# A change to a kernel

A Trainium2 kernel in raw Bass. Each change is traced through the code before it is run; then its result is given, and at the end why.

## The inputs

From the reference program:

~~~python
D_MODEL = 1024
BATCH = 1
SEQ = 512
DEPTH = 1
N_ATTN_HEADS = 8
ATTN_HEAD_DIM = 64
ATTN_WIDTH = N_ATTN_HEADS * ATTN_HEAD_DIM
MOBA_BLOCK = 256
MOBA_TOPK = 3
MOBA_QCHUNK = 64
ROPE_THETA = 10000.0
N_MLSTM_HEADS = 4
MLSTM_HEAD_DIM = 128
MLSTM_WIDTH = N_MLSTM_HEADS * MLSTM_HEAD_DIM
MLSTM_CHUNK = 64
MLSTM_CONV = 4
D_FF = 2816
FFN_CONV = 3
D_IN = 3 * ATTN_WIDTH + 4 * MLSTM_WIDTH + 2 * N_MLSTM_HEADS + 2 * D_MODEL
EPS = 1e-6
NEG = -1e30
kernel_name = "hybrid_moba_mlstm_convglu_block"
_drawn_inputs = setup_inputs
def setup_inputs(seed: int = 0) -> dict:
    key = jax.random.key(seed)
    ks = jax.random.split(key, 16)
    def nrm(k, shape, scale):
        return jax.random.normal(k, shape, jnp.float32) * scale
    x = nrm(ks[0], (BATCH, SEQ, D_MODEL), 1.0)
    positions = jnp.broadcast_to(jnp.arange(SEQ, dtype=jnp.int32), (BATCH, SEQ))
    return {
        "x": x,
        "positions": positions,
        "norm_mix_g": 1.0 + nrm(ks[1], (DEPTH, D_MODEL), 0.02),
        "w_in": nrm(ks[2], (DEPTH, D_MODEL, D_IN), D_MODEL ** -0.5),
        "conv_mlstm": nrm(ks[3], (DEPTH, MLSTM_CONV, 2 * MLSTM_WIDTH), MLSTM_CONV ** -0.5),
        "i_bias": nrm(ks[4], (DEPTH, N_MLSTM_HEADS), 0.1),
        "f_bias": 3.0 + nrm(ks[5], (DEPTH, N_MLSTM_HEADS), 0.5),
        "mlstm_norm_g": 1.0 + nrm(ks[6], (DEPTH, MLSTM_WIDTH), 0.02),
        "w_branch_attn": nrm(ks[7], (DEPTH, ATTN_WIDTH, D_MODEL), ATTN_WIDTH ** -0.5),
        "w_branch_mlstm": nrm(ks[8], (DEPTH, MLSTM_WIDTH, D_MODEL), MLSTM_WIDTH ** -0.5),
        "w_out": nrm(ks[9], (DEPTH, D_MODEL, D_MODEL), D_MODEL ** -0.5),
        "norm_ffn_g": 1.0 + nrm(ks[10], (DEPTH, D_MODEL), 0.02),
        "w_up": nrm(ks[11], (DEPTH, D_MODEL, 2 * D_FF), D_MODEL ** -0.5),
        "conv_ffn": nrm(ks[12], (DEPTH, FFN_CONV, 2 * D_FF), FFN_CONV ** -0.5),
        "w_down": nrm(ks[13], (DEPTH, D_FF, D_MODEL), D_FF ** -0.5),
        "norm_final_g": 1.0 + nrm(ks[14], (D_MODEL,), 0.02),
    }
def setup_inputs(seed=0):
    import zlib
    import numpy as np
    out = dict(_drawn_inputs(seed))
    spreads = {}
    factors = {'norm_mix_g': 4.526,
     'i_bias': 8.0,
     'mlstm_norm_g': 8.0,
     'norm_ffn_g': 4.043,
     'norm_final_g': 2.876}
    for name, (base, spread) in spreads.items():
        noise = np.random.default_rng([zlib.crc32(name.encode()), seed]).standard_normal(out[name].shape)
        drawn = base * np.exp(spread * noise) if base else spread * noise
        out[name] = __import__('jax').numpy.asarray(drawn.astype(out[name].dtype))
    for name, factor in factors.items():
        out[name] = (out[name] * factor).astype(out[name].dtype)
    return out
~~~

## The kernel

This version passes the check below. Parts that the changes do not touch are left out, as marked.

~~~python
from contextlib import ExitStack
import numpy as np
import concourse.bass as bass
from concourse import mybir
P = 128
F32 = mybir.dt.float32
F32R = mybir.dt.float32r
BF16 = mybir.dt.bfloat16
I32 = mybir.dt.int32
ALU = mybir.AluOpType
ACT = mybir.ActivationFunctionType
AX_X = mybir.AxisListType.X
SEQ, D = 512, 1024
NT = SEQ // P
KT = D // P
AH, AD = 8, 64
MH, MD = 4, 128
BW = 512
FF = 2816
NF = FF // P
GROUP = (12, 10)
EPS = 1e-6
NEG = -1e30
COL_IF = 7 * BW
COL_GA = COL_IF + 2 * MH
COL_GM = COL_GA + D
LOAD = 2048
TWO_PI = 6.283185307179586
ROUND = 1.5 * 2.0 ** 23
U_QA, U_KA, U_VA, U_QM, U_KM, U_VM, U_OM, U_GA0, U_GM0, U_GA1, U_B0, U_GM1, U_B1, U_O0, U_O1 = range(15)
N_UP = (2 * (U_O1 + 1), 2 * (U_O1 + 1) + GROUP[0] + GROUP[0] // 2)
N_DOWN = (N_UP[0] + GROUP[0], N_UP[1] + GROUP[1])
# ... lines 33 to 36 left out
def split_12bit(value, parts):
    out = []
    for _ in range(parts):
        e = int(np.floor(np.log2(abs(value)))) - 11
        q = round(value / 2.0 ** e) * 2.0 ** e
        out.append(q)
        value -= q
    return out
# ... lines 45 to 103 left out
        first = g * GROUP[0]
# ... lines 105 to 111 left out
def build(nc, x, positions, norm_mix_g, w_in, conv_mlstm, i_bias, f_bias, mlstm_norm_g, w_branch_attn,
# ... lines 113 to 116 left out
    w_in2 = w_in[0].rearrange("(k p) c -> p k c", p=P)
# ... lines 118 to 123 left out
    with ctx:
        base = [-(-nc.sbuf_base // 64) * 64]
        ctx.enter_context(nc.sbuf_tensor("arena", [P, (nc.sbuf_usable_end - base[0] - 64) // 4], F32))
# ... lines 127 to 131 left out
        def place(name, shape, dt, at):
            return nc.alloc_sbuf_tensor_at(name, shape, dt, offset=at)
        raw = place("w_raw", [P, 2, LOAD], F32, region(16384))
        w_hi = place("w_hi", [P, 4, LOAD], F32R, region(32768))
        w_lo = place("w_lo", [P, 4, LOAD], F32R, region(32768))
        at_h = region(32768)
        hT_hi = place("hT_hi", [P, KT, SEQ], F32R, at_h)
        hT_lo = place("hT_lo", [P, KT, SEQ], F32R, at_h + 16384)
# ... lines 140 to 142 left out
        x_sb = place("x_sb", [P, NT, D], F32, at_x)
# ... lines 144 to 150 left out
        at_a = region(16384)
        qT = place("qT", [P, 4, SEQ], F32, at_a)
        kT = place("kT", [P, 4, SEQ], F32, at_a + 8192)
        hmT_hi = place("hmT_hi", [P, 4, SEQ], F32R, at_a)
# ... lines 155 to 161 stand in the diff
        at_c = region(16384)
        rp = place("rp", [P, 2, 2, BW], F32, at_c)
        qr = place("qr", [P, 2, BW], F32, at_c + 8192)
        cosT = place("cosT", [P, NT, 32], F32, at_c + 12288)
# ... lines 166 to 171 left out
        trig = place("trig", [P, 8, P], F32, at_d)
# ... lines 173 to 176 left out
        wif_hi = place("wif_hi", [P, KT, P], F32R, at_e)
        wif_lo = place("wif_lo", [P, KT, P], F32R, at_e + 4096)
# ... lines 179 to 182 left out
        act_hi = place("act_hi", [P, GROUP[0], SEQ], F32R, at_b)
        act_lo = place("act_lo", [P, GROUP[0], SEQ], F32R, at_b + GROUP[0] * SEQ * 4)
# ... lines 185 to 193 left out
        ident = small("ident", [P, P], F32)
# ... lines 195 to 202 left out
        par_b = small("par_b", [P, 88], F32)
        wif_raw = small("wif_raw", [P, KT, 8], F32)
        stg_a = place("stg_a", [96, P], F32, at_d + 4096)
        stg_b = place("stg_b", [88, P], F32, at_d + 4608)
        pos_i = small("pos_i", [P, NT], I32)
        pos_f = small("pos_f", [P, NT], F32)
        invf = small("invf", [P, 32], F32)
        bias_if = small("bias_if", [36, 1], F32)
        ss = small("ss", [P, 16], F32)
        var = small("var", [P, 4], F32)
        seed_i = small("seed_i", [P, 4], I32)
        rstd = small("rstd", [P, 4], F32)
# ... lines 215 to 230 left out
        ps = ctx.enter_context(nc.psum_tensor("ps", [P, 8, 512], F32))
        def sem(name):
            return ctx.enter_context(nc.semaphore(name))
        bank_full = [sem(f"bank_full{b}") for b in range(8)]
        bank_free = [sem(f"bank_free{b}") for b in range(8)]
        raw_loaded = [sem(f"raw_loaded{i}") for i in range(2)]
# ... lines 237 to 248 stand in the diff
        max_ready, pv_done, tok_ready, at_hi_ready, atT_ready = (
            sem("max_ready"), sem("pv_done"), sem("tok_ready"), sem("at_hi_ready"), sem("atT_ready"))
        conv_tap, conv_tanh, conv_done = sem("conv_tap"), sem("conv_tanh"), sem("conv_done")
        ones_col = sem("ones_col")
        o_tanh, o_ready = sem("o_tanh"), sem("o_ready")
        em_ready, decay_ready, hm_raw, hm_sq, hm_ready = (
            sem("em_ready"), sem("decay_ready"), sem("hm_raw"), sem("hm_sq"), sem("hm_ready"))
        hm_hi_ready, hmT_ready = sem("hm_hi_ready"), sem("hmT_ready")
        m32_ready, mrg_hi_ready, mrg_ready = sem("m32_ready"), sem("mrg_hi_ready"), sem("mrg_ready")
        glu_tap, glu_silu, glu_prod, glu_hi, act_ready = (
            sem("glu_tap"), sem("glu_silu"), sem("glu_prod"), sem("glu_hi"), sem("act_ready"))
        down_used = sem("down_used")
        final_sq, out_ready = sem("final_sq"), sem("out_ready")
        dve_step, act_step, pool_step = sem("dve_step"), sem("act_step"), sem("pool_step")
        def wait_full(eng, tag):
            bank, _, full = plan[tag]
            eng.wait_ge(bank_full[bank], full)
# ... lines 266 to 268 left out
        def wait_bank(eng, tag):
            bank, k, _ = plan[tag]
            if k:
                eng.wait_ge(bank_free[bank], k)
        def B(tag):
            return ps[:, plan[tag][0], :]
        def fullsem(tag):
            return bank_full[plan[tag][0]]
        def freesem(tag):
            return bank_free[plan[tag][0]]
        class Steps:
# ... lines 280 to 285 left out
            def link(self, ins):
                self.eng.wait_ge(self.s, self.mark(ins))
        UNIT_LAST = {}
        for u in range(U_GA1 + 1):
            UNIT_LAST[u] = ("block", 4 * u + 3)
        UNIT_LAST[U_B0], UNIT_LAST[U_GM1], UNIT_LAST[U_B1] = ("y", 3, 1), ("gate", 3), ("y", 7, 1)
        UNIT_LAST[U_O0], UNIT_LAST[U_O1] = ("out", 3, 0), ("out", 3, 1)
        def wait_slot(eng, n):
# ... lines 294 to 299 stand in the diff
            for g in range(2):
                if N_UP[g] <= m < N_DOWN[g]:
                    wait_full(eng, ("up", g * GROUP[0] + m - N_UP[g], 1))
                    return
                last = N_DOWN[g] + GROUP[g] // 2 - 1
                if N_DOWN[g] <= m < last:
                    eng.wait_ge(down_used, (GROUP[0] // 2 - 1) * g + m - N_DOWN[g] + 1)
# ... lines 307 to 312 left out
        def _(sp):
            def load(n, parts, wait=True):
                if n >= 2 and wait:
                    sp.wait_ge(lo_ready, n - 1)
                for k, (src, shape) in enumerate(parts):
                    dst = raw[:, n % 2, k * 1024:(k + 1) * 1024].rearrange("p (k c) -> p k c", k=shape)
                    sp.dma_start(dst, src).then_inc(raw_loaded[n % 2], 16)
            def rect(w, k0, c0, cols):
                k = 1024 // cols
                return [(w[:, k0 + i * k:k0 + (i + 1) * k, c0:c0 + cols], k) for i in range(2)]
            def unit(u, w, c0):
                for half in range(2):
# ... lines 325 to 333 stand in the diff
            unit(U_GM0, w_in2, COL_GM)
            unit(U_GA1, w_in2, COL_GA + BW)
            load(2 * U_B0, rect(w_ba, 0, 0, BW))
            load(2 * U_B0 + 1, rect(w_bm, 0, 0, BW))
# ... lines 338 to 342 left out
            for g in range(2):
                with sp.Fori(0, GROUP[g] // 2) as it:
                    for j in range(2):
# ... lines 346 to 348 left out
                        for s in range(2):
                            dst = raw[:, n % 2, s * 1024:(s + 1) * 1024].rearrange("p (k c) -> p k c", k=KT)
                            sp.dma_start(dst, w_up2[:, :, bass.ds(col + s * FF, P)]).then_inc(raw_loaded[n % 2], 16)
# ... lines 352 to 354 left out
            for t in range(NT):
                sp.wait_ge(out_ready, t + 1)
                sp.dma_start(out_v[:, t, :], out_sb[:, t, :]).then_inc(out_stored, 16)
            sp.wait_ge(out_stored, 16 * NT)
# ... lines 359 to 369 stand in the diff
            steps.link(pool.tensor_copy(ident_b[:, :], ident[:, :]))
            steps.link(pool.affine_select(out=mask_ts[:, :], in_=mask_ts[:, :], compare_op=ALU.is_ge, fill=NEG,
                                          base=0, pattern=[[-1, P]], channel_multiplier=1))
# ... lines 373 to 378 stand in the diff
            pool.dma_start(x2[:, :, :], x_v).then_inc(x_again, 16)
            wait_full(pool, ("up", NF - 1, 1))
            pool.dma_start(gF[:, :], norm_final_g.partition_broadcast(P)).then_inc(gf_loaded, 16)
        @block.scalar
        def _(act):
# ... lines 384 to 399 stand in the diff
                act.activation(w_hi[:, n % 4, :], raw[:, n % 2, :], ACT.Copy).then_inc(hi_ready, 1)
            def norm_square(stage, t):
                if stage == 1:
                    act.wait_ge(x_loaded[t], 16)
                    src = x_sb
                else:
# ... lines 406 to 414 stand in the diff
                    wait_freed(act, (f"norm{stage}", t, j))
                    act.activation(hT_hi[:, 4 * j:4 * j + 4, t * P:(t + 1) * P], h32[:, t % 2, j, :, :],
# ... lines 417 to 428 stand in the diff
            act.wait_ge(wif_zeroed, 1)
            act.activation(wif_hi[:, :, 0:4], wif_raw[:, :, 0:4], ACT.Copy)
            act.activation(wif_hi[:, :, 32:36], wif_raw[:, :, 4:8], ACT.Copy).then_inc(wif_hi_ready, 1)
            act.wait_ge(angles_ready, 1)
            act.activation(cosT[:, :, :], trig[:, 1, :].rearrange("p (t c) -> p t c", t=NT), ACT.Sin, scale=TWO_PI)
            act.activation(sinT[:, :, 0, :], trig[:, 0, :].rearrange("p (t c) -> p t c", t=NT), ACT.Sin, scale=-TWO_PI)
            act.activation(sinT[:, :, 1, :], trig[:, 0, :].rearrange("p (t c) -> p t c", t=NT), ACT.Sin,
                           scale=TWO_PI).then_inc(trig_ready, 1)
# ... lines 437 to 552 left out
            def merge_hi(n):
                act.wait_ge(m32_ready, n + 1)
                dst = (mrg_hi0, mrg_hi1)[n // 4]
                act.activation(dst[:, n % 4, :], prob[:, n % 2, :], ACT.Copy, scale=0.5).then_inc(mrg_hi_ready, 1)
# ... lines 557 to 560 left out
            for m in range(4):
                wait_full(act, ("gate", m))
                if m == 0:
                    act.wait_ge(m32_ready, 4)
# ... lines 565 to 581 stand in the diff
            def glu(g, f, n, bank_at, it):
                f0 = g * GROUP[0]
                for s in range(2):
                    bank, _, full = plan[("up", f, s)]
                    act.wait_ge(bank_full[bank], 2 * it + full)
                    if s == 1:
                        pass
                    act.activation(cv[:, f % 2, s, :], ps[:, bank, :], ACT.Copy,
                                   scale=tap_f(2, 4 * it + (f + NF * s))).then_inc(glu_tap, 1)
# ... lines 591 to 601 left out
            for g in range(2):
                f0, n0 = g * GROUP[0], N_UP[g]
                first = 0
                if g == 0:
                    for j in range(4):
                        glu(g, f0 + j, n0 + j, None, 0)
                    first = 4
                loops = (GROUP[g] - first) // 4
# ... lines 610 to 623 left out
        def _(dve):
            steps = Steps(dve, dve_step)
            link, mark = steps.link, steps.mark
            def split_lo(n):
                dve.wait_ge(hi_ready, n + 1)
                dve.tensor_tensor(w_lo[:, n % 4, :], raw[:, n % 2, :], w_hi[:, n % 4, :].bitcast(F32),
                                  ALU.subtract).then_inc(lo_ready, 1)
            def rsqrt(sums, count, cols):
                v, y, t = var[:, 0:cols], rstd[:, 0:cols], newt[:, 0:cols]
                link(dve.tensor_scalar(v, sums, 1.0 / count, EPS, ALU.mult, ALU.add))
                link(dve.tensor_scalar(seed_i[:, 0:cols], v.bitcast(I32), 1, None, ALU.logical_shift_right))
                link(dve.tensor_scalar(y.bitcast(I32), seed_i[:, 0:cols], -1.0, float(0x5F3759DF), ALU.mult, ALU.add))
                for _ in range(3):
# ... lines 637 to 654 stand in the diff
            def norm_lo(stage, t):
                for j in range(2):
                    dve.wait_ge(h_hi_ready, 8 * (stage - 1) + 2 * t + j + 1)
# ... lines 658 to 708 stand in the diff
                              ALU.subtract).then_inc(wif_ready, 1)
            split_lo(2)
            split_lo(3)
            dve.wait_ge(trig_ready, 1)
            def rope(c):
                t, tag, b = c % NT, ("block", c), c % 2
                wait_full(dve, tag)
                src = B(tag).rearrange("p (h s c) -> p h s c", h=AH, s=2)
# ... lines 717 to 721 left out
                for s in range(2):
                    sb = sinT[:, t, s, :].unsqueeze(1).to_broadcast([P, AH, 32])
                    ins = dve.tensor_tensor(m2[:, :, s, :], src[:, :, 1 - s, :], sb, ALU.mult)
# ... lines 725 to 773 left out
            def decay_mask(i):
# ... lines 775 to 780 left out
                ins = dve.tensor_tensor(em[:, 0, :].rearrange("p (h t) -> p h t", h=MH),
# ... lines 782 to 810 left out
            def mlstm_norm(i):
# ... lines 812 to 814 left out
                for h in range(MH):
                    sl = slice(h * P, (h + 1) * P)
                    ins = dve.scalar_tensor_tensor(em[:, 1, sl], em[:, 1, sl], rstd[:, h:h + 1], o_sig[:, i, sl],
# ... lines 818 to 829 left out
            for c in range(NBLK):
# ... lines 831 to 835 left out
                if 12 <= c < 20:
# ... lines 837 to 839 left out
                    for sh in (1, 2, 3):
                        ins = dve.scalar_tensor_tensor(a[:, sh:], B(tag)[:, 0:SEQ - sh], tap_m(3 - sh, m), a[:, sh:],
# ... lines 842 to 880 left out
            def merge(n):
                ga = (gate_a0, gate_a1)[n // 4][:, n % 4, :]
                if n == 0:
                    wait_freed(dve, ("block", 39))
                if n == 4:
                    wait_freed(dve, ("gate", 3))
                for s, gt in ((0, ga), (1, gate_m[:, n % 4, :])):
                    tag = ("y", n, s)
                    wait_full(dve, tag)
                    dst = (prob, probT)[s][:, n % 2, :]
                    dve.scalar_tensor_tensor(dst, gt, 1.0, B(tag), ALU.add, ALU.mult).then_inc(freesem(tag), 1)
                wait_freed(dve, ("y", n, 0))
                wait_freed(dve, ("y", n, 1))
                dve.tensor_tensor(prob[:, n % 2, :], prob[:, n % 2, :], probT[:, n % 2, :], ALU.add).then_inc(m32_ready, 1)
                dve.wait_ge(mrg_hi_ready, n + 1)
                hi, lo = ((mrg_hi0, mrg_lo0), (mrg_hi1, mrg_lo1))[n // 4]
                dve.scalar_tensor_tensor(lo[:, n % 4, :], prob[:, n % 2, :], 0.5, hi[:, n % 4, :].bitcast(F32),
                                         ALU.mult, ALU.subtract).then_inc(mrg_ready, 1)
            for n in range(4):
                merge(n)
            split_lo(2 * U_B0 + 4)
# ... lines 902 to 936 stand in the diff
            split_lo(2 * U_O1 + 5)
            def glu(g, f, n, it, step):
                f0 = g * GROUP[0]
                banks = [plan[("up", f, s)] for s in range(2)]
                for sh in (1, 2):
                    for s in range(2):
# ... lines 943 to 947 left out
                        ins = dve.scalar_tensor_tensor(a[:, sh:], ps[:, banks[s][0], 0:SEQ - sh],
# ... lines 949 to 959 left out
                sl = bass.ds(4 * it + (f - f0), 1)
                dve.tensor_tensor(act_lo[:, sl, :], sil[:, f % 2:f % 2 + 1, :], act_hi[:, sl, :].bitcast(F32),
                                  ALU.subtract).then_inc(act_ready, 1)
            for g in range(2):
                f0, n0 = g * GROUP[0], N_UP[g]
                first = 0
                if g == 0:
# ... lines 967 to 969 left out
                    first = 4
                loops = (GROUP[g] - first) // 4
                with dve.Fori(0, loops) as it:
                    for j in range(4):
                        glu(g, f0 + first + j, n0 + first + j, it, 8 * it + (steps.n + 2 * j))
                steps.n += 8 * loops
# ... lines 976 to 982 stand in the diff
                    for n in range(2):
                        tag = ("down", g, t, n)
                        wait_full(dve, tag)
                        sl = x2[:, t, n * 512:(n + 1) * 512]
                        if g == 1:
                            wait_freed(dve, ("down", 0, t, n))
                        else:
                            wait_freed(dve, ("out", t, n))
                        dve.tensor_tensor(sl, B(tag), sl, ALU.add).then_inc(freesem(tag), 1)
                    if g == 1:
                        dve.wait_ge(final_sq, t + 1)
                        rsqrt(ss[:, t:t + 1], D, 1)
                        if t == 0:
# ... lines 996 to 1001 stand in the diff
                pe.matmul(dst, l_hi, r_hi, start=start, stop=False)
                pe.matmul(dst, l_hi, r_lo, start=False, stop=False)
                return pe.matmul(dst, l_lo, r_hi, start=False, stop=stop)
            def wslice(n, cols):
                k = LOAD // cols
                return [w[:, n % 4, :].rearrange("p (k c) -> p k c", k=k) for w in (w_hi, w_lo)]
            def token_block(tag, u, t, src=None):
                wait_bank(pe, tag)
                for k in range(KT):
# ... lines 1011 to 1016 stand in the diff
                        lh, ll = hT_hi[:, k, sl], hT_lo[:, k, sl]
                    else:
                        lh, ll = src(k, t)
                    ins = mm3(B(tag), lh, ll, wh[:, k % 4, :], wl[:, k % 4, :], k == 0, k == KT - 1)
                ins.then_inc(fullsem(tag), 1)
            def feature_block(tag, u, m):
                wait_bank(pe, tag)
                for k in range(KT):
                    n = 2 * u + k // 4
                    if k % 4 == 0:
                        pe.wait_ge(lo_ready, n + 1)
                    wh, wl = wslice(n, 512)
                    sl = slice(m * P, (m + 1) * P)
                    ins = mm3(B(tag), wh[:, k % 4, sl], wl[:, k % 4, sl], hT_hi[:, k, :], hT_lo[:, k, :],
# ... lines 1031 to 1046 stand in the diff
            pe.wait_ge(consts, 2)
            def score(g):
                i, hp = g // 4, g % 4
                n = (i + 1) * P
# ... lines 1051 to 1122 left out
            def m_T(i):
# ... lines 1124 to 1126 left out
                for k in range(4):
                    ins = pe.transpose(B(tag)[:, k * P:(k + 1) * P], em[:, 1, k * P:(k + 1) * P], ident[:, :])
                ins.then_inc(fullsem(tag), 1)
            for c in range(NBLK):
# ... lines 1131 to 1144 stand in the diff
                    if c == 1:
                        pe.wait_ge(params_ready, 2)
                    pe.wait_ge(rope_done, c)
                    for k in range(4):
                        ins = pe.transpose(B(rt)[:, k * P:(k + 1) * P], qr[:, (c - 1) % 2, k * P:(k + 1) * P], ident[:, :])
                    ins.then_inc(fullsem(rt), 1)
# ... lines 1151 to 1185 left out
            def branches(u, n):
                m = n % 4
                for s, (src_hi, src_lo) in enumerate(((atT_hi, atT_lo), (hmT_hi, hmT_lo))):
# ... lines 1189 to 1196 left out
                    wh, wl = wslice(2 * u + s, 512)
                    sl = slice(m * P, (m + 1) * P)
                    for k in range(4):
                        ins = mm3(B(tag), wh[:, k, sl], wl[:, k, sl], src_hi[:, k, :], src_lo[:, k, :], k == 0, k == 3)
                    ins.then_inc(fullsem(tag), 1)
# ... lines 1202 to 1204 left out
                feature_block(("gate", m), U_GM1, m)
            for n in range(4, 8):
                branches(U_B1, n)
            def merged(k, t):
# ... lines 1209 to 1222 stand in the diff
                    bank, k0, _ = plan[("up", f, s)]
                    pe.wait_ge(bank_free[bank], 2 * it + k0)
                    wh, wl = [w[:, n % 4, s * 1024:(s + 1) * 1024].rearrange("p (k c) -> p k c", k=KT) for w in (w_hi, w_lo)]
                    for k in range(KT):
# ... lines 1227 to 1261 stand in the diff
    import numpy as _np
    import concourse.bacc as _bacc
    from concourse import mybir as _mybir
    from concourse.bass_utils import run_bass_kernel_spmd as _run
# ... lines 1266 to 1273 left out
    args.append(nc.dram_tensor("inv_freq", freq.shape, _mybir.dt.float32, kind="ExternalInput").ap())
# ... lines 1275 to 1278 left out
~~~

## The check

Each version is built for the chip and then run in the instruction-level simulator with its race detector on. The run must end, and the outputs must be finite and agree with the reference within bounds. A version can fail by a data race, a semaphore race, a deadlock, NaN or inf, wrong values, a read of memory that it has not written, or a refusal by the build. The simulator fills memory that was never written with NaN and refuses most reads of bytes that still belong to an earlier tile.

## Change 1, to the kernel above

~~~diff
--- before.py
+++ after.py
@@ -155,7 +155,8 @@
         hmT_lo = place("hmT_lo", [P, 4, SEQ], F32R, at_a + 8192)
         x2 = place("x2", [P, NT, D], F32, at_a)
         at_b = region(16384)
-        xs = place("xs", [P, 2, D], F32, at_b)
+        sq = place("sq", [P, D], F32, at_b)
+        diag = place("diag", [P, NT, P], F32, at_b + 4096)
         h32 = place("h32", [P, 2, 2, 4, P], F32, at_b + 8192)
         atT_hi = place("atT_hi", [P, 4, SEQ], F32R, at_b)
         atT_lo = place("atT_lo", [P, 4, SEQ], F32R, at_b + 8192)
@@ -237,12 +238,13 @@
         hi_ready, lo_ready = sem("hi_ready"), sem("lo_ready")
         x_loaded = [sem(f"x_loaded{t}") for t in range(NT)]
         x_again = sem("x_again")
-        params_loaded, pos_loaded, wif_loaded = sem("params_loaded"), sem("pos_loaded"), sem("wif_loaded")
+        params_loaded, rest_loaded = sem("params_loaded"), sem("rest_loaded")
+        pos_loaded, wif_loaded = sem("pos_loaded"), sem("wif_loaded")
         gf_loaded, out_stored = sem("gf_loaded"), sem("out_stored")
         consts = sem("consts")
         wif_zeroed, wif_hi_ready, wif_ready = sem("wif_zeroed"), sem("wif_hi_ready"), sem("wif_ready")
         stage_T, params_ready = sem("stage_T"), sem("params_ready")
-        sumsq_ready, xs_ready, h_hi_ready, hT_ready = sem("sumsq_ready"), sem("xs_ready"), sem("h_hi_ready"), sem("hT_ready")
+        sumsq_ready, diag_ready, h_hi_ready, hT_ready = sem("sumsq_ready"), sem("diag_ready"), sem("h_hi_ready"), sem("hT_ready")
         angles_ready, trig_ready = sem("angles_ready"), sem("trig_ready")
         rope_done = sem("rope_done")
         f_row, f_abs, f_ln, rows_ready, expm_ready = sem("f_row"), sem("f_abs"), sem("f_ln"), sem("rows_ready"), sem("expm_ready")
@@ -294,6 +296,9 @@
             m = n - 4
             if m < 0:
                 return
+            if m in (2 * U_B0, 2 * U_B1):
+                wait_full(eng, ("y", 3 if m == 2 * U_B0 else 7, 0))
+                return
             if m < N_UP[0]:
                 wait_full(eng, UNIT_LAST[m // 2])
                 return
@@ -325,9 +330,10 @@
                     load(2 * u + half, rect(w, 4 * half, c0, BW))
             sp.dma_start(x_sb[:, 0, :], x_v[:, 0, :]).then_inc(x_loaded[0], 16)
             load(0, rect(w_in2, 0, 0, BW))
-            load(1, rect(w_in2, 4, 0, BW))
             for t in range(1, NT):
                 sp.dma_start(x_sb[:, t, :], x_v[:, t, :]).then_inc(x_loaded[t], 16)
+                if t == 1:
+                    load(1, rect(w_in2, 4, 0, BW))
             for u in range(U_KA, U_OM + 1):
                 unit(u, w_in2, u * BW)
             unit(U_GA0, w_in2, COL_GA)
@@ -359,11 +365,21 @@
         @block.gpsimd
         def _(pool):
             steps = Steps(pool, pool_step)
-            pool.memset(wif_hi[:, :, :].bitcast(F32), 0.0)
-            pool.memset(wif_lo[:, :, :].bitcast(F32), 0.0).then_inc(wif_zeroed, 1)
             steps.link(pool.memset(ident[:, :], 0.0))
             pool.affine_select(out=ident[:, :], in_=ident[:, :], compare_op=ALU.not_equal, fill=1.0, base=0,
                                pattern=[[-1, P]], channel_multiplier=1).then_inc(consts, 1)
+            pool.dma_start(stg_a[16:48, :], conv_mlstm[0].rearrange("j (c p) -> (j c) p", p=P)).then_inc(rest_loaded, 16)
+            pool.dma_start(stg_a[48:52, :], mlstm_norm_g[0].rearrange("(k p) -> k p", p=P)).then_inc(rest_loaded, 16)
+            pool.dma_start(stg_a[52:96, :], conv_ffn[0, 2].rearrange("(c p) -> c p", p=P)).then_inc(rest_loaded, 16)
+            pool.dma_start(stg_b[:, :], conv_ffn[0, 0:2].rearrange("j (c p) -> (j c) p", p=P)).then_inc(rest_loaded, 16)
+            pool.dma_start(pos_i[:, :], positions.rearrange("o (t p) -> p (o t)", p=P),
+                           allow_slow_non_contiguous=True).then_inc(pos_loaded, 16)
+            pool.dma_start(invf[:, :], inv_freq[0].partition_broadcast(P)).then_inc(pos_loaded, 16)
+            pool.dma_start(bias_if[0:4, :], i_bias.rearrange("o h -> h o")).then_inc(pos_loaded, 16)
+            pool.dma_start(bias_if[32:36, :], f_bias.rearrange("o h -> h o")).then_inc(pos_loaded, 16)
+            pool.dma_start(wif_raw[:, :, :], w_in2[:, :, COL_IF:COL_IF + 8]).then_inc(wif_loaded, 16)
+            pool.memset(wif_hi[:, :, :].bitcast(F32), 0.0)
+            pool.memset(wif_lo[:, :, :].bitcast(F32), 0.0).then_inc(wif_zeroed, 1)
             pool.memset(mask_ts[:, :], 0.0)
             pool.memset(mask_st[:, :], 0.0)
             pool.wait_ge(consts, 1)
@@ -373,6 +389,35 @@
             steps.link(pool.affine_select(out=mask_st[:, :], in_=mask_st[:, :], compare_op=ALU.is_ge, fill=NEG,
                                           base=0, pattern=[[1, P]], channel_multiplier=-1))
             pool.memset(ones_r[:, :], 1.0).then_inc(consts, 1)
+            ang, a_hi, a_lo, acc, t0, t1 = (trig[:, s, :] for s in (2, 3, 4, 0, 5, 6))
+            pool.wait_ge(pos_loaded, 64)
+            steps.link(pool.tensor_copy(pos_f[:, :], pos_i[:, :]))
+            steps.link(pool.tensor_tensor(ang.rearrange("p (t c) -> p t c", t=NT),
+                                   pos_f[:, :].unsqueeze(2).to_broadcast([P, NT, 32]),
+                                   invf[:, :].unsqueeze(1).to_broadcast([P, NT, 32]), ALU.mult))
+            steps.link(pool.tensor_scalar(t0, ang, 4097.0, None, ALU.mult))
+            steps.link(pool.tensor_tensor(t1, t0, ang, ALU.subtract))
+            steps.link(pool.tensor_tensor(a_hi, t0, t1, ALU.subtract))
+            steps.link(pool.tensor_tensor(a_lo, ang, a_hi, ALU.subtract))
+            c1, c2, c3, c4 = split_12bit(1.0 / TWO_PI, 4)
+            steps.link(pool.tensor_scalar(acc, a_hi, c4, None, ALU.mult))
+            for part, c in ((a_lo, c3), (a_hi, c3), (a_lo, c2)):
+                steps.link(pool.tensor_scalar(t0, part, c, None, ALU.mult))
+                steps.link(pool.tensor_tensor(acc, acc, t0, ALU.add))
+            for part, c in ((a_lo, c1), (a_hi, c2), (a_hi, c1)):
+                steps.link(pool.tensor_scalar(t0, part, c, None, ALU.mult))
+                steps.link(pool.tensor_scalar(t1, t0, ROUND, -ROUND, ALU.add, ALU.add))
+                steps.link(pool.tensor_tensor(t0, t0, t1, ALU.subtract))
+                steps.link(pool.tensor_tensor(acc, acc, t0, ALU.add))
+            for dst, shift in ((trig[:, 1, :], 0.25), (acc, 0.0)):
+                steps.link(pool.tensor_scalar(t0, acc, shift, None, ALU.add))
+                steps.link(pool.tensor_scalar(t1, t0, ROUND, -ROUND, ALU.add, ALU.add))
+                steps.link(pool.tensor_tensor(t0, t0, t1, ALU.subtract))
+                ins = pool.tensor_scalar(dst, t0, -0.4999999, 0.4999999, ALU.max, ALU.min)
+                if shift:
+                    steps.link(ins)
+                else:
+                    ins.then_inc(angles_ready, 1)
             pool.wait_ge(conv_done, 8)
             pool.memset(vm[:, :, :, MD:MD + 1], 1.0).then_inc(ones_col, 1)
             wait_full(pool, ("y", 7, 1))
@@ -384,16 +429,6 @@
             steps = Steps(act, act_step)
             act.dma_start(stg_a[0:8, :], norm_mix_g[0].rearrange("(k p) -> k p", p=P)).then_inc(params_loaded, 16)
             act.dma_start(stg_a[8:16, :], norm_ffn_g[0].rearrange("(k p) -> k p", p=P)).then_inc(params_loaded, 16)
-            act.dma_start(stg_a[16:48, :], conv_mlstm[0].rearrange("j (c p) -> (j c) p", p=P)).then_inc(params_loaded, 16)
-            act.dma_start(stg_a[48:52, :], mlstm_norm_g[0].rearrange("(k p) -> k p", p=P)).then_inc(params_loaded, 16)
-            act.dma_start(stg_a[52:96, :], conv_ffn[0, 2].rearrange("(c p) -> c p", p=P)).then_inc(params_loaded, 16)
-            act.dma_start(stg_b[:, :], conv_ffn[0, 0:2].rearrange("j (c p) -> (j c) p", p=P)).then_inc(params_loaded, 16)
-            act.dma_start(pos_i[:, :], positions.rearrange("o (t p) -> p (o t)", p=P),
-                          allow_slow_non_contiguous=True).then_inc(pos_loaded, 16)
-            act.dma_start(invf[:, :], inv_freq[0].partition_broadcast(P)).then_inc(pos_loaded, 16)
-            act.dma_start(bias_if[0:4, :], i_bias.rearrange("o h -> h o")).then_inc(pos_loaded, 16)
-            act.dma_start(bias_if[32:36, :], f_bias.rearrange("o h -> h o")).then_inc(pos_loaded, 16)
-            act.dma_start(wif_raw[:, :, :], w_in2[:, :, COL_IF:COL_IF + 8]).then_inc(wif_loaded, 16)
             def split_hi(n):
                 act.wait_ge(raw_loaded[n % 2], 32 * (n // 2 + 1))
                 wait_slot(act, n)
@@ -406,9 +441,9 @@
                     wait_freed(act, ("out", t, 0))
                     wait_freed(act, ("out", t, 1))
                     src = x2
-                if t >= 2:
-                    wait_full(act, (f"norm{stage}", t - 2, 1))
-                act.activation(xs[:, t % 2, :], src[:, t, :], ACT.Square,
+                if t or stage == 2:
+                    act.wait_ge(sumsq_ready, 4 * (stage - 1) + t)
+                act.activation(sq[:, :], src[:, t, :], ACT.Square,
                                accum_out=ss[:, t:t + 1]).then_inc(sumsq_ready, 1)
             def norm_hi(stage, t):
                 for j in range(2):
@@ -417,12 +452,12 @@
                                    ACT.Copy).then_inc(h_hi_ready, 1)
             norm_square(1, 0)
             split_hi(0)
+            norm_square(1, 1)
             norm_hi(1, 0)
+            norm_square(1, 2)
+            norm_square(1, 3)
             split_hi(1)
-            norm_square(1, 1)
-            norm_square(1, 2)
             norm_hi(1, 1)
-            norm_square(1, 3)
             norm_hi(1, 2)
             norm_hi(1, 3)
             act.wait_ge(wif_loaded, 16)
@@ -565,17 +600,17 @@
                 act.activation(gate_m[:, m, :], B(("gate", m)), ACT.Tanh, scale=0.5).then_inc(freesem(("gate", m)), 1)
             split_hi(2 * U_GM1 + 4)
             split_hi(2 * U_GM1 + 5)
-            for n in range(4, 8):
-                if n == 7:
-                    split_hi(2 * U_B1 + 4)
-                    split_hi(2 * U_B1 + 5)
+            for n in range(4, 7):
                 merge_hi(n)
+            split_hi(2 * U_B1 + 4)
+            merge_hi(7)
+            split_hi(2 * U_B1 + 5)
             for t in range(NT - 1):
                 norm_square(2, t)
                 norm_hi(2, t)
             split_hi(2 * U_O0 + 4)
+            norm_square(2, 3)
             split_hi(2 * U_O0 + 5)
-            norm_square(2, 3)
             norm_hi(2, 3)
             split_hi(2 * U_O1 + 4)
             split_hi(2 * U_O1 + 5)
@@ -637,18 +672,19 @@
                     link(dve.scalar_tensor_tensor(t, y, -0.5, y, ALU.mult, ALU.mult))
                     link(dve.tensor_tensor(t, t, v, ALU.mult))
                     link(dve.scalar_tensor_tensor(y, t, 1.5, y, ALU.add, ALU.mult))
-            def norm_scale(stage, t):
-                src = x_sb if stage == 1 else x2
-                dve.wait_ge(sumsq_ready, 4 * (stage - 1) + t + 1)
-                rsqrt(ss[:, t:t + 1], D, 1)
-                dve.tensor_scalar(xs[:, t % 2, :], src[:, t, :], rstd[:, 0:1], None, ALU.mult).then_inc(xs_ready, 1)
+            def norm_diag(stage, first, count):
+                dve.wait_ge(sumsq_ready, 4 * (stage - 1) + first + count)
+                rsqrt(ss[:, first:first + count], D, count)
+                for i in range(count):
+                    dve.tensor_scalar(diag[:, first + i, :], ident[:, :], rstd[:, i:i + 1], None,
+                                      ALU.mult).then_inc(diag_ready, 1)
             def norm_gain(stage, t):
                 gT = g1T if stage == 1 else g2T
                 for j in range(2):
                     tag = (f"norm{stage}", t, j)
                     wait_full(dve, tag)
                     if stage == 1 and t == 0 and j == 0:
-                        dve.wait_ge(params_ready, 2)
+                        dve.wait_ge(params_ready, 1)
                     dve.tensor_tensor(h32[:, t % 2, j, :, :], B(tag).rearrange("p (k t) -> p k t", k=4),
                                       gT[:, 4 * j:4 * j + 4].unsqueeze(2).to_broadcast([P, 4, P]),
                                       ALU.mult).then_inc(freesem(tag), 1)
@@ -658,51 +694,22 @@
                     sl = slice(t * P, (t + 1) * P)
                     dve.tensor_tensor(hT_lo[:, 4 * j:4 * j + 4, sl], h32[:, t % 2, j, :, :],
                                       hT_hi[:, 4 * j:4 * j + 4, sl].bitcast(F32), ALU.subtract).then_inc(hT_ready, 1)
+            dve.wait_ge(consts, 1)
+            norm_diag(1, 0, 1)
             dve.wait_ge(stage_T, 1)
             dve.tensor_copy(par_a[:, :], ps[:, 6, 0:96]).then_inc(params_ready, 1)
-            dve.tensor_copy(par_b[:, :], ps[:, 6, 96:184]).then_inc(params_ready, 1)
-            norm_scale(1, 0)
             norm_gain(1, 0)
             split_lo(0)
             norm_lo(1, 0)
-            norm_scale(1, 1)
+            norm_diag(1, 1, 3)
             split_lo(1)
             norm_gain(1, 1)
-            norm_scale(1, 2)
             norm_lo(1, 1)
             norm_gain(1, 2)
-            norm_scale(1, 3)
             norm_lo(1, 2)
+            dve.tensor_copy(par_b[:, :], ps[:, 6, 96:184]).then_inc(params_ready, 1)
             norm_gain(1, 3)
             norm_lo(1, 3)
-            ang, a_hi, a_lo, acc, t0, t1 = (trig[:, s, :] for s in (2, 3, 4, 0, 5, 6))
-            dve.wait_ge(pos_loaded, 64)
-            link(dve.tensor_copy(pos_f[:, :], pos_i[:, :]))
-            link(dve.tensor_tensor(ang.rearrange("p (t c) -> p t c", t=NT),
-                                   pos_f[:, :].unsqueeze(2).to_broadcast([P, NT, 32]),
-                                   invf[:, :].unsqueeze(1).to_broadcast([P, NT, 32]), ALU.mult))
-            link(dve.scalar_tensor_tensor(t0, ang, 4097.0, ang, ALU.mult, ALU.subtract))
-            link(dve.scalar_tensor_tensor(a_hi, ang, 4097.0, t0, ALU.mult, ALU.subtract))
-            link(dve.tensor_tensor(a_lo, ang, a_hi, ALU.subtract))
-            c1, c2, c3, c4 = split_12bit(1.0 / TWO_PI, 4)
-            link(dve.tensor_scalar(acc, a_hi, c4, None, ALU.mult))
-            link(dve.scalar_tensor_tensor(acc, a_lo, c3, acc, ALU.mult, ALU.add))
-            link(dve.scalar_tensor_tensor(acc, a_hi, c3, acc, ALU.mult, ALU.add))
-            link(dve.scalar_tensor_tensor(acc, a_lo, c2, acc, ALU.mult, ALU.add))
-            for part, c in ((a_lo, c1), (a_hi, c2), (a_hi, c1)):
-                link(dve.tensor_scalar(t0, part, c, None, ALU.mult))
-                link(dve.tensor_scalar(t1, t0, ROUND, -ROUND, ALU.add, ALU.add))
-                link(dve.tensor_tensor(t0, t0, t1, ALU.subtract))
-                link(dve.tensor_tensor(acc, acc, t0, ALU.add))
-            for dst, shift in ((trig[:, 1, :], 0.25), (acc, 0.0)):
-                link(dve.tensor_scalar(t0, acc, shift, None, ALU.add))
-                link(dve.tensor_scalar(t1, t0, ROUND, -ROUND, ALU.add, ALU.add))
-                link(dve.tensor_tensor(t0, t0, t1, ALU.subtract))
-                ins = dve.tensor_scalar(dst, t0, -0.4999999, 0.4999999, ALU.max, ALU.min)
-                if shift:
-                    link(ins)
-                else:
-                    ins.then_inc(angles_ready, 1)
             dve.wait_ge(wif_hi_ready, 1)
             dve.tensor_tensor(wif_lo[:, :, 0:4], wif_raw[:, :, 0:4], wif_hi[:, :, 0:4].bitcast(F32), ALU.subtract)
             dve.tensor_tensor(wif_lo[:, :, 32:36], wif_raw[:, :, 4:8], wif_hi[:, :, 32:36].bitcast(F32),
@@ -902,35 +909,29 @@
             split_lo(2 * U_B0 + 5)
             split_lo(2 * U_GM1 + 4)
             split_lo(2 * U_GM1 + 5)
-            for n in range(4, 8):
-                if n == 7:
-                    split_lo(2 * U_B1 + 4)
-                    split_lo(2 * U_B1 + 5)
+            for n in range(4, 7):
                 merge(n)
-            def residual(t):
-                if t == 0:
+            split_lo(2 * U_B1 + 4)
+            merge(7)
+            split_lo(2 * U_B1 + 5)
+            def residual(t, n):
+                if t == 0 and n == 0:
                     dve.wait_ge(x_again, 16)
-                for n in range(2):
-                    tag = ("out", t, n)
-                    wait_full(dve, tag)
-                    sl = x2[:, t, n * 512:(n + 1) * 512]
-                    dve.tensor_tensor(sl, B(tag), sl, ALU.add).then_inc(freesem(tag), 1)
-            residual(0)
-            norm_scale(2, 0)
-            norm_gain(2, 0)
-            norm_lo(2, 0)
-            residual(1)
-            norm_scale(2, 1)
-            norm_gain(2, 1)
-            norm_lo(2, 1)
-            residual(2)
-            norm_scale(2, 2)
-            norm_gain(2, 2)
-            norm_lo(2, 2)
+                tag = ("out", t, n)
+                wait_full(dve, tag)
+                sl = x2[:, t, n * 512:(n + 1) * 512]
+                dve.tensor_tensor(sl, B(tag), sl, ALU.add).then_inc(freesem(tag), 1)
+            for t in range(NT - 1):
+                residual(t, 0)
+                residual(t, 1)
+                norm_diag(2, t, 1)
+                norm_gain(2, t)
+                norm_lo(2, t)
+            residual(3, 0)
             split_lo(2 * U_O0 + 4)
+            residual(3, 1)
+            norm_diag(2, 3, 1)
             split_lo(2 * U_O0 + 5)
-            residual(3)
-            norm_scale(2, 3)
             norm_gain(2, 3)
             norm_lo(2, 3)
             split_lo(2 * U_O1 + 4)
@@ -976,7 +977,7 @@
                 for j in range(first + 4 * loops, GROUP[g]):
                     glu(g, f0 + j, n0 + j, 0, steps.n)
                     steps.n += 2
-                for d in range(GROUP[g] // 2):
+                for d in range(GROUP[g] // 2 - 1):
                     if N_DOWN[g] + d + 4 < N_LOADS:
                         split_lo(N_DOWN[g] + d + 4)
                 for t in range(NT):
@@ -996,6 +997,8 @@
                             dve.wait_ge(gf_loaded, 16)
                         dve.scalar_tensor_tensor(out_sb[:, t, :], x2[:, t, :], rstd[:, 0:1], gF[:, :], ALU.mult,
                                                  ALU.mult).then_inc(out_ready, 1)
+                if g == 0:
+                    split_lo(N_DOWN[0] + GROUP[0] // 2 + 3)
         @block.tensor
         def _(pe):
             def mm3(dst, l_hi, l_lo, r_hi, r_lo, start, stop):
@@ -1011,6 +1014,10 @@
                     n = 2 * u + k // 4
                     if k % 4 == 0:
                         pe.wait_ge(lo_ready, n + 1)
+                        if u == U_QA:
+                            pe.wait_ge(hT_ready, 2 * t + k // 4 + 1)
+                    elif u == U_O0 and t == 0:
+                        pe.wait_ge(mrg_ready, k + 1)
                     wh, wl = wslice(n, 512)
                     if src is None:
                         sl = slice(t * P, (t + 1) * P)
@@ -1031,16 +1038,18 @@
                               k == 0, k == KT - 1)
                 ins.then_inc(fullsem(tag), 1)
             def norm_T(stage, t):
-                pe.wait_ge(xs_ready, 4 * (stage - 1) + t + 1)
+                src = x_sb if stage == 1 else x2
+                pe.wait_ge(diag_ready, 4 * (stage - 1) + t + 1)
                 for j in range(2):
                     tag = (f"norm{stage}", t, j)
                     wait_bank(pe, tag)
                     for k in range(4):
-                        ins = pe.transpose(B(tag)[:, k * P:(k + 1) * P], xs[:, t % 2, (4 * j + k) * P:(4 * j + k + 1) * P],
-                                           ident[:, :])
+                        ins = pe.matmul(B(tag)[:, k * P:(k + 1) * P], src[:, t, (4 * j + k) * P:(4 * j + k + 1) * P],
+                                        diag[:, t, :], start=True, stop=True)
                     ins.then_inc(fullsem(tag), 1)
             pe.wait_ge(consts, 1)
-            pe.wait_ge(params_loaded, 96)
+            pe.wait_ge(params_loaded, 32)
+            pe.wait_ge(rest_loaded, 64)
             pe.transpose(ps[:, 6, 0:96], stg_a[:, :], ident[0:96, 0:96])
             pe.transpose(ps[:, 6, 96:184], stg_b[:, :], ident[0:88, 0:88]).then_inc(stage_T, 1)
             norm_T(1, 0)
@@ -1131,14 +1140,14 @@
                 u, m = c // 4, c % 4
                 tag = ("block", c)
                 if c < 2:
-                    for t in ((1, 2), (3,))[c]:
+                    for t in ((), (1, 2))[c]:
                         norm_T(1, t)
-                if c < NT:
-                    pe.wait_ge(hT_ready, 2 * (c + 1))
                 if u in (U_QM, U_KM, U_GA0, U_GM0, U_GA1):
                     feature_block(tag, u, m)
                 else:
                     token_block(tag, u, m)
+                if c == 1:
+                    norm_T(1, 3)
                 if 1 <= c <= 8:
                     rt = ("rope", c - 1)
                     wait_bank(pe, rt)
@@ -1209,14 +1218,12 @@
                 hi, lo = ((mrg_hi0, mrg_lo0), (mrg_hi1, mrg_lo1))[k // 4]
                 sl = slice(t * P, (t + 1) * P)
                 return hi[:, k % 4, sl], lo[:, k % 4, sl]
-            pe.wait_ge(mrg_ready, 8)
+            pe.wait_ge(mrg_ready, 5)
             for t in range(NT):
                 for n in range(2):
                     token_block(("out", t, n), U_O0 + n, t, merged)
                     if n == 0 and t >= 1:
                         norm_T(2, t - 1)
-            norm_T(2, NT - 1)
-            pe.wait_ge(hT_ready, 16)
             def up(f, n, it):
                 pe.wait_ge(lo_ready, 4 * it + (n + 1))
                 for s in range(2):
@@ -1227,35 +1234,68 @@
                         ins = mm3(ps[:, bank, :], wh[:, k, :], wl[:, k, :], hT_hi[:, k, :], hT_lo[:, k, :],
                                   k == 0, k == KT - 1)
                     ins.then_inc(bank_full[bank], 1)
+            def up_first():
+                n = N_UP[0]
+                pe.wait_ge(lo_ready, n + 1)
+                for part in range(2):
+                    cols = (slice(0, 3 * P), slice(3 * P, SEQ))[part]
+                    if part == 0:
+                        pe.wait_ge(hT_ready, 14)
+                    else:
+                        pe.wait_ge(hT_ready, 16)
+                    for s in range(2):
+                        tag = ("up", 0, s)
+                        if part == 0:
+                            wait_bank(pe, tag)
+                        wh, wl = [w[:, n % 4, s * 1024:(s + 1) * 1024].rearrange("p (k c) -> p k c", k=KT) for w in (w_hi, w_lo)]
+                        for k in range(KT):
+                            ins = mm3(B(tag)[:, cols], wh[:, k, :], wl[:, k, :], hT_hi[:, k, cols], hT_lo[:, k, cols],
+                                      k == 0, k == KT - 1)
+                            if part == 0 and s == 0 and k == KT - 1:
+                                norm_T(2, NT - 1)
+                        if part == 1:
+                            ins.then_inc(fullsem(tag), 1)
+            up_first()
             for g in range(2):
                 f0, n0 = g * GROUP[0], N_UP[g]
-                loops = GROUP[g] // 4
+                first = 0
+                if g == 0:
+                    for j in range(1, 4):
+                        up(f0 + j, n0 + j, 0)
+                    first = 4
+                loops = (GROUP[g] - first) // 4
                 with pe.Fori(0, loops) as it:
                     for j in range(4):
-                        up(f0 + j, n0 + j, it)
-                for j in range(4 * loops, GROUP[g]):
+                        up(f0 + first + j, n0 + first + j, it)
+                for j in range(first + 4 * loops, GROUP[g]):
                     up(f0 + j, n0 + j, 0)
                 nd = GROUP[g] // 2
-                for d in range(nd):
-                    n = N_DOWN[g] + d
-                    pe.wait_ge(lo_ready, n + 1)
+                def down(d, t, c):
+                    tag, n = ("down", g, t, c), N_DOWN[g] + d
+                    if d == 0:
+                        wait_bank(pe, tag)
+                    wh, wl = wslice(n, 1024)
+                    sl, cs = slice(t * P, (t + 1) * P), slice(c * 512, (c + 1) * 512)
+                    for k in range(2):
+                        ins = mm3(B(tag), act_hi[:, 2 * d + k, sl], act_lo[:, 2 * d + k, sl], wh[:, k, cs], wl[:, k, cs],
+                                  d == 0 and k == 0, d == nd - 1 and k == 1)
+                    if d == nd - 1:
+                        ins.then_inc(fullsem(tag), 1)
+                    return ins
+                together = nd - 1 if g == 0 else nd - 2
+                for d in range(together):
+                    pe.wait_ge(lo_ready, N_DOWN[g] + d + 1)
                     pe.wait_ge(act_ready, f0 + 2 * d + 2)
-                    wh, wl = wslice(n, 1024)
-                    order = (2, 3, 0, 1) if d == 0 else range(NT)
-                    for t in order:
+                    for t in (2, 3, 0, 1) if d == 0 else range(NT):
                         for c in range(2):
-                            tag = ("down", g, t, c)
-                            if d == 0:
-                                wait_bank(pe, tag)
-                            for k in range(2):
-                                sl = slice(t * P, (t + 1) * P)
-                                cs = slice(c * 512, (c + 1) * 512)
-                                ins = mm3(B(tag), act_hi[:, 2 * d + k, sl], act_lo[:, 2 * d + k, sl],
-                                          wh[:, k, cs], wl[:, k, cs], d == 0 and k == 0, d == nd - 1 and k == 1)
-                            if d == nd - 1:
-                                ins.then_inc(fullsem(tag), 1)
-                    if d < nd - 1:
-                        ins.then_inc(down_used, 1)
+                            ins = down(d, t, c)
+                    ins.then_inc(down_used, 1)
+                pe.wait_ge(lo_ready, N_DOWN[g] + nd)
+                pe.wait_ge(act_ready, f0 + 2 * nd)
+                for t in range(NT):
+                    for c in range(2):
+                        for d in range(together, nd):
+                            down(d, t, c)
 _INS = ["x", "positions", "norm_mix_g", "w_in", "conv_mlstm", "i_bias", "f_bias", "mlstm_norm_g", "w_branch_attn",
         "w_branch_mlstm", "w_out", "norm_ffn_g", "w_up", "conv_ffn", "w_down", "norm_final_g"]
 def kernel(**inputs):
~~~

### Trace

1. Inventory, in diff order.
- `xs` becomes `sq` (at_b+0, 4096 B) and `diag` (at_b+4096, 2048 B). `h32` stays at at_b+8192.
- `rest_loaded` and `diag_ready` are new semaphores.
- `wait_slot` gets an earlier release for m = 20 and m = 24.
- SP: load(1) moves after x tile 1.
- Pool: takes nine DMAs and the whole angle computation on `trig`.
- ACT: loses those DMAs; squares, splits and merges are reordered.
- DVE: `norm_diag` replaces `norm_scale`; the par_b copy comes later; residual is per half; one split_lo moves behind the g=0 evacuation.
- PE: finer hT_ready and mrg_ready waits; norm_T by matmul with `diag`; `up_first`; first=4 for g=0; a regrouped down tail.

2. Arena at at_b. Is any byte shared? `sq` ends at 4096, `diag` at 6144, and `h32` spans 8192 to 16384, so the three are disjoint. `act_hi` overlays them: f=0 and 1 cover `sq`, f=2 covers `diag`, f=4 starts `h32`. The first glu waits for the up(0,s) full, which `up_first` raises only in part 1, after norm_T(2,3) on PE and after `hT_ready, 16`. The Trainium skill's TensorE page says matmuls complete in program order, so the diag reads are over. Stage 2 squares wait for out(t,0) and out(t,1) freed, which come after every branch read of atT.

3. The single `sq` buffer. norm_square(1,1) waits sumsq_ready 1, (1,2) waits 2, (1,3) waits 3, and (2,0) waits 4. Each write follows completion of the one before.

4. norm_T arithmetic. The matmul gives lhsT.T @ rhs, so out[feature, token] = x[token, feature]·rstd[token], the same orientation as the transpose. Four start=True matmuls land in one bank. The skill's PSUM page says first_mm clears bits and not data, and each group is a single matmul, so nothing is lost. Operands are fp32 in SBUF and the output is 128 columns of fp32 PSUM.
 - Who wrote the operands? x_sb: x_loaded → ACT → sumsq_ready → DVE → diag_ready → PE. x2: residual freed → ACT square → the same chain.
 - `ident` for DVE: `dve.wait_ge(consts, 1)`.
 - What overlays x_sb is left out; norm_T(1,3) reads it after block 1.

5. rsqrt with three columns. `norm_diag(1, 1, 3)` waits sumsq 1+3 = 4, reads ss[:,1:4], and writes rstd[:,0:3]. var, seed_i and rstd have 4 columns; newt's width is left out, though mlstm_norm reads rstd per head for four heads. The last step is linked, so the diag products read finished values.

6. Start-up by hand.
 - PE: norm_T(1,0), then block 0 with lo_ready 1 and hT 1, then lo_ready 2 and hT 2. DVE supplies them with gain(1,0), split_lo(0), norm_lo(1,0), diag 1..3, split_lo(1). ACT has square 3 and split_hi(1) before norm_hi(1,1); none needs PE beyond norm_T(1,0).
 - c=1: norm_T(1,1) and (1,2), diag 2 and 3. Block 1 needs hT 3 and 4, from norm_lo(1,1). Then norm_T(1,3), then rope 0, which waits params_ready 2 and rope_done 1. par_b's copy precedes norm_gain(1,3), and rope(0) follows it; norm_T(1,3) is already issued. No cycle.
 - c=3 ends at hT 8, so later blocks see the full hT.

7. Late par_b copy. Could PE overwrite bank 6 first? The printed guard is params_ready 2 before rope 0. Whether norm1 or block 0/1 tags use bank 6 stands in the left-out plan. norm_gain reads gains from par_a, covered by params_ready 1. par_b holds stg_b, the two ffn taps, used much later behind rope fulls.

8. Does the new PE order agree with the unchanged plan? Block 0 now precedes norm1 tile 1, and up(0,0) precedes norm2 tile 3. If one of those pairs shared a bank, a wait_bank would wait for a free that comes later. The plan lines are left out; no printed line shows such a share. This remains open.

9. Pool. `rest_loaded` 4·16 = 64, params_loaded 2·16 = 32, pos_loaded 4·16 = 64: all are full totals. The angle chain is linked at every step, which the skill's GPSIMD page makes necessary only across cores. a_hi = t0 − (t0 − ang) is the usual 12-bit split; products with 12-bit constants are exact, and the clamp keeps Sin within π. All operands are SBUF. trig ends at at_d+4096, where stg_a begins. wif memsets still precede wif_zeroed.

10. Slot release. m=20 is the w_ba half, read only by s=0, last in y(3,0); m=24 likewise y(7,0). ACT: merge_hi(6), split_hi(28), merge_hi(7), split_hi(29); DVE mirrors it. PE issues y(7,0) and y(7,1) without needing split 28. load(28) needs lo_ready 27, already met.

11. Output projection. `mrg_ready, 5` covers k=0 and k=4; k=1..3 ask 2..4; k=5,6,7 ask 6,7,8. Every merged row is covered at t=0, n=0.

12. Tail of stage 2. DVE: residual(3,0), split_lo(30), residual(3,1), diag, split_lo(31), gain. ACT: split_hi(30) on out(3,0) full, square(2,3), split_hi(31). PE: out(3,1), then up_first with lo_ready 31, hT 14, eight k on columns 0..383, norm_T(2,3) on diag 8. No wait looks forward, apart from step 8's bank question.

13. up_first groups. Does part 1's start damage part 0? Part 0 of that bank closed at k=7 and part 1 uses columns 384..511; only bits are cleared. hT 14 is token tiles 0..2, exactly 3·128 columns. The full is raised once per bank, as before.

14. PE loop with first=4: up(4+j, 34+j, it) for it=0,1. lo_ready is 4·it+35+j, and the slot (34+j)%4 is stable over it. DVE and ACT already used this form.

15. Down. g=0: together=5, five down_used, tail d=5 with lo_ready 48. g=1: nd=5, together=3, down_used 6..8; the only user is load 62 (m=58), which needs 6. Tail lo_ready 63, act_ready 22. start at d=0 and stop at d=nd−1 still hold per bank.
 - split_lo: 46..50, then 51 after the g=0 evacuation. PE up(15) needs lo_ready 52; from PE the evacuation needs only g=0 fulls, already issued.

16. Weighing. No printed line yields a certain fault. Riskiest new access: norm_T(2,3) reading `diag` under `act_hi`, closed by part 1's `then_inc(fullsem(tag), 1)` following it on PE. The residual risk is the unseen bank plan under the new order, which would appear as a deadlock. The forecast is a pass.

Verdict before the run: it passes the check (chance of passing: 80 in 100).

### Result

The version passed the check.

## Why change 1 passed

A near version deadlocked:

~~~text
DeadlockException: Deadlock detected!
simulate(): machine quiescent with 24 timeline(s) still parked — deadlock:
  core 0 I-143: parked on SemWait { wait: SyncWait { sync_type: semaphore, id: 119, ant_name: Some("lo_ready"), wait_mode: sem_ge_imm, wait_value: Some(3), wait_reg: None }, receive_overhead_ns: 0 }
  core 0 I-1485: parked on SemWait { wait: SyncWait { sync_type: semaphore, id: 104, ant_name: Some("bank_full4"), wait_mode: sem_ge_imm, wait_value: Some(2), wait_reg: None }, receive_overhead_ns: 7 }
[cut]
~~~

From that version to this one:

~~~diff
--- before.py
+++ after.py
@@ -1143,10 +1143,10 @@
                     for t in ((), (1, 2))[c]:
                         norm_T(1, t)
-                if c == 2:
-                    norm_T(1, 3)
                 if u in (U_QM, U_KM, U_GA0, U_GM0, U_GA1):
                     feature_block(tag, u, m)
                 else:
                     token_block(tag, u, m)
+                if c == 1:
+                    norm_T(1, 3)
                 if 1 <= c <= 8:
                     rt = ("rope", c - 1)
~~~

The place that the near version broke is the order of PE against DVE around the first rope transpose. On DVE, `rope(0)` comes after `norm_gain(1, 3)`, whose `wait_full(dve, tag)` needs the product of `norm_T(1, 3)`. At c = 1 PE waits `pe.wait_ge(rope_done, c)`, that is `rope_done` 1. So `norm_T(1, 3)` must be issued before that wait. The lines that keep it right are `if c == 1:` and `norm_T(1, 3)`, after block 1 and before `if 1 <= c <= 8:`.

The near version had it under `if c == 2:`, behind the rope wait of c = 1. PE then waited for `rope(0)`, and DVE waited in `norm_gain(1, 3)` for PE. The `bank_full4` wait for 2 is likely that DVE wait; the message does not name its engine, and the bank plan is left out. The `lo_ready` wait for 3 is likely `load(4, ...)` on SP, `sp.wait_ge(lo_ready, n - 1)`: the third increment is `split_lo(2)`, which DVE reaches only after `norm_lo(1, 3)`.

The other wait there, `params_ready` 2, is safe in both versions, since the `par_b` copy stands before `norm_gain(1, 3)`. The rule comes from the code: each engine runs its listed waits in order.

On a chip. No chip run of this version is shown, and a pass in the simulator leaves that open.

The trace in hindsight. The forecast was right. Step 6 decided it: "rope(0) follows it; norm_T(1,3) is already issued. No cycle." That is the order the near version lacked.

Step 9 is false in a detail: "The angle chain is linked at every step". The last `tensor_scalar` is not linked; it does `ins.then_inc(angles_ready, 1)`. Nothing later in the chain reads it, so the conclusion stands.

Step 8 rested on the left-out bank plan and omitted two pairs: block 0 now also precedes norm1 tile 2, and block 1 precedes norm1 tile 3. The pass settles that none of these orders deadlocks in the simulator. Step 5 rested on the unseen width of `newt`, and step 7 on where the gains lie in `par_a`. Step 16 named another place as riskiest.

To carry over. When a producer on one engine is moved later among that engine's waits, check each wait it now stands behind: if the engine that satisfies that wait must first consume this producer's result, the two engines deadlock.
